# A change to a kernel

A Trainium2 kernel in Tile for eight cores. Each change is traced through the code before it is run; then its result is given, and at the end why.

## The inputs

From the reference program:

~~~python
D_MODEL = 1024
BATCH = 1
SEQ = 512
DEPTH = 1
CHUNK = 64
QUERY_BLOCK = 128
HEAD_DIM = 64
SB_HEADS = 8
RW_HEADS = 8
BRANCH_WIDTH = 512
N_BRANCHES = 2
DECAY_LORA = 64
ICLR_LORA = 64
GATE_LORA = 160
D_FF = 2816
CONV_WIDTH = 3
NORM_EPS = 1e-6
GN_EPS = 64e-5
SB_COLS = 3 * BRANCH_WIDTH
RW_COLS = 3 * BRANCH_WIDTH + DECAY_LORA + ICLR_LORA + GATE_LORA
GATE_COLS = N_BRANCHES * D_MODEL
IN_COLS = SB_COLS + RW_COLS + GATE_COLS
kernel_name = "stickbreak_rwkv7_gated_hybrid"
_drawn_inputs = setup_float32
def setup_float32(seed: int = 0) -> dict:
    key = jax.random.key(0)
    ks = jax.random.split(key, 26)
    L = DEPTH
    def nrm(k, shape, scale):
        return scale * jax.random.normal(k, shape, jnp.float32)
    def gain(k, shape):
        return 1.0 + 0.02 * jax.random.normal(k, shape, jnp.float32)
    return {
        "x": jax.random.normal(ks[0], (BATCH, SEQ, D_MODEL), jnp.float32),
        "attn_norm_g": gain(ks[1], (L, D_MODEL)),
        "w_in": nrm(ks[2], (L, D_MODEL, IN_COLS), D_MODEL ** -0.5),
        "q_norm_g": gain(ks[3], (L, HEAD_DIM)),
        "k_norm_g": gain(ks[4], (L, HEAD_DIM)),
        "rwkv_shift_mu": jax.random.uniform(ks[5], (L, RW_COLS), jnp.float32),
        "decay_base": jax.random.uniform(ks[6], (L, BRANCH_WIDTH), jnp.float32, minval=-6.0, maxval=1.0),
        "decay_up": nrm(ks[7], (L, DECAY_LORA, BRANCH_WIDTH), 0.5 * DECAY_LORA ** -0.5),
        "iclr_base": jax.random.uniform(ks[8], (L, BRANCH_WIDTH), jnp.float32, minval=-1.0, maxval=1.0),
        "iclr_up": nrm(ks[9], (L, ICLR_LORA, BRANCH_WIDTH), 0.5 * ICLR_LORA ** -0.5),
        "out_gate_up": nrm(ks[10], (L, GATE_LORA, BRANCH_WIDTH), GATE_LORA ** -0.5),
        "key_k": 0.85 + 0.02 * jax.random.normal(ks[11], (L, BRANCH_WIDTH), jnp.float32),
        "key_a": gain(ks[12], (L, BRANCH_WIDTH)),
        "bonus_rk": nrm(ks[13], (L, RW_HEADS, HEAD_DIM), 0.1),
        "group_norm_w": gain(ks[14], (L, BRANCH_WIDTH)),
        "group_norm_b": nrm(ks[15], (L, BRANCH_WIDTH), 0.02),
        "branch_gate_b": nrm(ks[16], (L, N_BRANCHES, D_MODEL), 0.02),
        "w_branch": nrm(ks[17], (L, N_BRANCHES, BRANCH_WIDTH, D_MODEL), BRANCH_WIDTH ** -0.5),
        "w_out": nrm(ks[18], (L, D_MODEL, D_MODEL), D_MODEL ** -0.5),
        "ffn_norm_g": gain(ks[19], (L, D_MODEL)),
        "w_ffn_up": nrm(ks[20], (L, D_MODEL, 2 * D_FF), D_MODEL ** -0.5),
        "ffn_conv_w": nrm(ks[21], (L, CONV_WIDTH, 2 * D_FF), CONV_WIDTH ** -0.5),
        "ffn_conv_b": nrm(ks[22], (L, 2 * D_FF), 0.02),
        "w_ffn_down": nrm(ks[23], (L, D_FF, D_MODEL), D_FF ** -0.5),
    }
def setup_float32(seed=0):
    import zlib
    import numpy as np
    out = dict(_drawn_inputs(seed))
    spreads = {}
    factors = {'attn_norm_g': 3.549,
     'q_norm_g': 200.0,
     'k_norm_g': 200.0,
     'decay_up': 7.688,
     'key_k': 200.0,
     'key_a': 8.0,
     'group_norm_w': 185.15,
     'group_norm_b': 191.933,
     'branch_gate_b': 8.0,
     'ffn_norm_g': 21.847,
     'ffn_conv_b': 22.493}
    for name, (base, spread) in spreads.items():
        noise = np.random.default_rng([zlib.crc32(name.encode()), seed]).standard_normal(out[name].shape)
        drawn = base * np.exp(spread * noise) if base else spread * noise
        out[name] = __import__('jax').numpy.asarray(drawn.astype(out[name].dtype))
    for name, factor in factors.items():
        out[name] = (out[name] * factor).astype(out[name].dtype)
    return out
def setup_inputs():
    return {k: jnp.asarray(v).astype(jnp.bfloat16) for k, v in setup_float32(0).items()}
~~~

## The kernel

This version passes the check below. Parts that the changes do not touch are left out, as marked.

~~~python
from contextlib import ExitStack
import numpy as np
import ml_dtypes
import concourse.bass as bass
import concourse.tile as tile
from concourse import mybir
GROUPS = [list(range(8))]
AF = mybir.ActivationFunctionType
ALU = mybir.AluOpType
BF = mybir.dt.bfloat16
F32 = mybir.dt.float32
NORM_EPS = 1e-6
GN_EPS = 64e-5
DECAY_SCALE = float(np.exp(-0.5))
NEG = -1.0e30
WARM0 = 7
WARM0B = 9
WARM1 = 4
WARM2 = 2
WARM3 = 1
ORDER = """
r_wa r_k r_ksh r_u r_r r_n r_v s_qkP r_E s_qkA r_A1 s_pg0:0
# ... lines 23 to 76 left out
def kernel(tc, ins, outs):
    nc = tc.nc
    V, A, G, T = nc.vector, nc.scalar, nc.gpsimd, nc.tensor
    mm = T.matmul
# ... lines 81 to 83 left out
    NCT = ctab.shape[1]
    NC1 = coff["EARLY"]
    with ExitStack() as es:
        P = es.enter_context(tc.sbuf_pool(name="sb", bufs=1))
        WK = es.enter_context(tc.sbuf_pool(name="wk", bufs=2))
        es2 = ExitStack()
        PR = es2.enter_context(tc.psum_pool(name="pr", bufs=4))
        PB = es2.enter_context(tc.psum_pool(name="pb", bufs=3))
        es.enter_context(tc.manual_schedule(engines={mybir.EngineType.Activation, mybir.EngineType.SP, mybir.EngineType.PE, mybir.EngineType.DVE, mybir.EngineType.Pool}))
        def ps(name):
            return PR.tile([128, 512], F32, name=name, tag="bank")
        def pl(name):
            return PR.tile([128, 512], F32, name=name, tag="long", bufs=1)
        def pb(name):
            return PB.tile([128, 512], F32, name=name, tag="bank")
        def copy2(i, out, in_):
            if i == 0:
                V.tensor_copy(out=out, in_=in_)
            else:
                A.copy(out, in_)
        xs = P.tile([64, 1024], BF, name="xs")
        nc.sync.dma_start(out=xs[:], in_=ins["x"][0])
        rg8 = P.tile([8, 128], BF, name="rg8")
        nc.sync.dma_start(out=rg8[:], in_=ins["attn_norm_g"][0].rearrange("(k p) -> k p", p=128))
        ct = P.tile([128, NC1], BF, name="ct")
        nc.sync.dma_start(out=ct[:], in_=cdram[:, 0:NC1])
        ct2 = P.tile([128, NCT - NC1], BF, name="ct2")
        def C(n):
            o, w = coff[n]
            return ct[:, o:o + w] if o < NC1 else ct2[:, o - NC1:o - NC1 + w]
        ident = C("ident")
        wi = ins["w_in"][0].rearrange("(k p) c -> p k c", p=128)
        mu = ins["rwkv_shift_mu"]
        w_wa = P.tile([128, 8, 128], BF, name="w_wa")
        nc.sync.dma_start(out=w_wa[:], in_=wi[:, :, 3072:3200])
        rb = P.tile([4, 128], BF, name="rb")
        ra = P.tile([10, 64], BF, name="ra")
        w_rw = P.tile([128, 3, 8, 64], BF, name="w_rw")
        dup_w = P.tile([128, 64], BF, name="dup_w")
        nc.sync.dma_start(out=ra[0:3, :], in_=mu[0, 0:1536].rearrange("(i c) -> i c", i=3)[:, bass.ds(pid * 64, 64)])
        rows = ("decay_base", "iclr_base", "key_k", "key_a", "bonus_rk", "group_norm_w", "group_norm_b")
        one = P.tile([128, 512], BF, name="one")
        G.memset(one[:], 1.0)
        G.memset(rb[:], 0.0)
        epsn = P.tile([128, 1], F32, name="epsn")
        G.memset(epsn[:], NORM_EPS)
        H = P.tile([128, 8, 8, 64], BF, name="H", tag="H")
# ... lines 131 to 136 left out
        epsg = P.tile([128, 1], F32, name="epsg")
        G.memset(epsg[:], GN_EPS)
        rst = P.tile([128, 256], F32, name="rst")
        G.memset(rst[:], 1.0)
        G.memset(rst[:].rearrange("p (c t) -> p c t", t=64)[:, :, 0:1], 0.0)
        zero = P.tile([128, 128], BF, name="zero")
        G.memset(zero[:], 0.0)
        zero128 = zero[:]
        for i in range(7):
            G.dma_start(out=ra[3 + i:4 + i, :], in_=ins[rows[i]][0, 0:1, :] if i == 4 else ins[rows[i]][0:1, :])
        pwm = pl("pwm")
        for i in range(WARM0):
# ... lines 149 to 151 left out
        junk = P.tile([64, 1024], BF, name="junk", tag="nla")
        ss = P.tile([64, 1], F32, name="ss")
        ss2 = P.tile([64, 2], F32, name="ss2")
# ... lines 155 to 157 left out
        rs1 = P.tile([64, 1], F32, name="rs1")
# ... lines 159 to 161 left out
        hn = P.tile([64, 1024], BF, name="hn", tag="nlb")
# ... lines 163 to 165 left out
        cG = P.tile([128, 8], F32, name="cG")
        V.tensor_copy(out=cG[:], in_=pg8[:].bitcast(BF)[:, 0:8])
        hl = P.tile([128, 8, 64], BF, name="hl")
# ... lines 169 to 172 left out
        def gather(cc, dst, src, make):
            for i in range(2):
                ks = slice(4 * i, 4 * i + 4)
                make(ks)
                inc = cc.remote_dma_broadcast_einops(dst[:, :, ks, :].rearrange("p r k t -> p r (k t)"), src[:, ks, :].rearrange("p k t -> p (k t)"), remote_sem=cc.sems[i], repeat="R p f -> S p R f")
                cc.wait_inc(cc.sems[i], inc, acquire=[dst[:, :, ks, :]])
        gather(cc1, H, hl, lambda ks: V.tensor_tensor(hl[:, ks], ptb[:, ks], cG[:, ks].unsqueeze(2).to_broadcast([128, 4, 64]), ALU.mult))
        es1.close()
        def hold(tile_ap, src_ap):
            G.tensor_copy(out=tile_ap, in_=src_ap)
# ... lines 183 to 188 left out
        OB = P.tile([128, 8, 64], BF, name="OB")
# ... lines 190 to 193 left out
        xT = P.tile([128, 8, 64], BF, name="xT")
# ... lines 195 to 199 left out
        cB = P.tile([128, 4], F32, name="cB")
        V.tensor_copy(out=cB[:], in_=pc[:].bitcast(BF)[:, 0:4])
        omB = P.tile([128, 3], F32, name="omB")
        V.tensor_scalar(omB[:], cB[:, 0:3], -1.0, 1.0, ALU.mult, ALU.add)
        qkg = P.tile([128, 1], F32, name="qkg")
        V.tensor_copy(out=qkg[:], in_=cB[:, 3:4])
        V.tensor_scalar(qkg[0:64, :], cB[0:64, 3:4], 0.125, None, ALU.mult)
        w_sb = P.tile([128, 8, 128], BF, name="w_sb")
# ... lines 208 to 210 left out
        w_g = P.tile([128, 8, 128], BF, name="w_g")
        nc.sync.dma_start(out=w_g[:], in_=wi[:, :, 3200:3328])
        w_vg = P.tile([128, 8, 96], BF, name="w_vg")
        nc.sync.dma_start(out=w_vg[:, :, 0:64], in_=wi[:, :, bass.ds(pid * 64 + 1024, 64)])
        nc.sync.dma_start(out=w_vg[:, :, 64:96], in_=wi[:, :, 3328:3360])
        w_pg = P.tile([128, 2, 8, 128], BF, name="w_pg")
        for i in range(2):
            nc.sync.dma_start(out=w_pg[:, i], in_=wi[:, :, bass.ds(pid * 128 + (3360 + 1024 * i), 128)])
        ogu = P.tile([128, 2, 64], BF, name="ogu")
        nc.sync.dma_start(out=ogu[:, 0, :], in_=ins["out_gate_up"][0, 0:128, :])
        nc.sync.dma_start(out=ogu[64:96, 1, :], in_=ins["out_gate_up"][0, 128:160, :])
        rc = P.tile([34, 128], BF, name="rc")
# ... lines 223 to 227 left out
        for i in range(3):
            n = 128 if i < 2 else 96
            for t in range(3):
                nc.sync.dma_start(out=rc[10 + i * 6 + 2 * t:12 + i * 6 + 2 * t, 0:n], in_=cw[t, :, bass.ds(pid * 352 + 128 * i, n)])
            nc.sync.dma_start(out=rc[28 + 2 * i:30 + 2 * i, 0:n], in_=cbb[0, :, bass.ds(pid * 352 + 128 * i, n)])
        w_br = P.tile([128, 8, 1024], BF, name="w_br", tag="w_br")
        for n in range(2):
            nc.sync.dma_start(out=w_br[64 * n:64 * n + 64], in_=ins["w_branch"][0, n].rearrange("(h c) d -> c h d", c=64))
        w_o = P.tile([128, 8, 1024], BF, name="w_o", tag="w_o")
        nc.sync.dma_start(out=w_o[:], in_=ins["w_out"][0].rearrange("(k p) d -> p k d", p=128))
        w_up = P.tile([128, 2, 8, 352], BF, name="w_up")
# ... lines 239 to 241 left out
        w_dn = P.tile([128, 3, 1024], BF, name="w_dn")
        nc.sync.dma_start(out=w_dn[:, 0:2, :], in_=ins["w_ffn_down"][0, 0:256, :].rearrange("(k p) d -> p k d", p=128))
        nc.sync.dma_start(out=w_dn[0:96, 2, :], in_=ins["w_ffn_down"][0, 256:352, :])
        def proj_full(dst, w):
            for k in range(8):
                mm(dst, w[:, k, :], H[:, :, k, :], start=k == 0, stop=k == 7)
        def proj_packed(dst, w):
            for k in range(8):
                for h in range(2):
                    mm(dst[64 * h:64 * h + 64, 0:256], w[:, k, :], H[:, 4 * h:4 * h + 4, k, :], start=k == 0, stop=k == 7)
        j2 = lambda t: t[:].rearrange("p (j t) -> p j t", j=2)
        c4 = lambda t: t[:].rearrange("p j (c t) -> p (j c) t", t=64)
        def two(ap, n):
            return ap.unsqueeze(1).to_broadcast([128, 2, n])
        def v256(p):
            return p[:].rearrange("p (j c) -> p j c", j=2)
        def v128(p, o=0):
            return p[:, o:o + 256].rearrange("p (j c) -> p j c", j=2)
        cA = P.tile([128, 10], F32, name="cA")
        MU_R, MU_K, MU_V, DB, IB, KK, KA, BRK, GW, GB = [cA[:, i:i + 1] for i in range(10)]
        omA = P.tile([128, 3], F32, name="omA")
        omKA = P.tile([128, 1], F32, name="omKA")
# ... lines 264 to 273 left out
        def r_wa():
            pwa = [ps("pwa0"), ps("pwa1")]
            a = WK.tile([128, 513], F32, name="shf", tag="shf")
            G.memset(a[:, 0:1], 0.0)
            r.xwa = P.tile([128, 512], BF, name="xwa")
# ... lines 279 to 282 left out
            for h in range(2):
                c = slice(256 * h, 256 * h + 256)
                A.activation(a[:, 256 * h + 1:256 * h + 257], pwa[h][:, 0:256], AF.Copy, scale=cB[:, 0:1])
                V.scalar_tensor_tensor(r.xwa[:, c], pwa[h][:, 0:256], omB[:, 0:1], a[:, c], ALU.mult, ALU.add)
            for h in range(2):
                c = slice(256 * h, 256 * h + 256)
                A.activation(r.xwa[0:64, c], r.xwa[0:64, c], AF.Tanh)
        def r_k():
            r.pk = ps("prk")
            proj_packed(r.pk, w_rw[:, 1])
        def shift_a(pp, i):
            a = WK.tile([128, 257], F32, name="shp", tag="shp")
            G.memset(a[0:64, 0:1], 0.0)
            A.activation(a[:, 1:257], pp[:, 0:256], AF.Copy, scale=cA[:, i:i + 1])
            A.activation(a[64:128, 0:1], pp[0:64, 255:256], AF.Copy, scale=cA[0:64, i:i + 1])
            return a
        def shift_v(pp, i, a, out):
            V.scalar_tensor_tensor(out, pp[:, 0:256], omA[:, i:i + 1], a[:, 0:256], ALU.mult, ALU.add)
        def r_ksh():
            a = WK.tile([128, 257], F32, name="shp", tag="shp")
            G.memset(a[0:64, 0:1], 0.0)
            V.tensor_scalar(a[:, 1:257], r.pk[:, 0:256], MU_K, None, ALU.mult)
            V.tensor_scalar(a[64:128, 0:1], r.pk[0:64, 255:256], cA[0:64, 1:2], None, ALU.mult)
            r.xk = P.tile([128, 256], F32, name="xk", tag="xk")
            shift_v(r.pk, 1, a, r.xk[:])
        def r_u():
# ... lines 309 to 314 left out
            r.sg = P.tile([128, 256], F32, name="sg", tag="sg")
            A.activation(r.sg[:], pu[:, 0:256], AF.Sigmoid, bias=DB)
            r.ic = P.tile([128, 256], F32, name="ic")
            A.activation(r.ic[:], pic[:, 0:256], AF.Sigmoid, bias=IB)
            r.ls = P.tile([128, 256], F32, name="ls", tag="ls")
            V.tensor_tensor_scan(r.ls[:], rst[:], r.sg[:], 0.0, ALU.mult, ALU.add)
            r.lm = P.tile([128, 256], F32, name="lm", tag="lm")
            V.tensor_tensor(r.lm[:], r.ls[:], r.sg[:], ALU.subtract)
            r.ksq = P.tile([128, 256], BF, name="ksq")
            A.activation(r.ksq[:], r.xk[:], AF.Square, scale=KK)
            A.preload_act_table_set(SET6)
        def r_r():
            r.pr = ps("prr")
            proj_packed(r.pr, w_rw[:, 0])
        def r_n():
            pn = ps("pn")
            mm(pn[:, 0:256], C("bd"), r.ksq[:], start=True, stop=True)
            r.rn = P.tile([128, 256], F32, name="rn", tag="rn")
            V.tensor_scalar(r.rn[:], pn[:, 0:256], 1e-24, None, ALU.max)
        def r_v():
            r.pv = pb("prv")
            proj_packed(r.pv, w_rw[:, 2])
        def r_E():
            A.activation(r.rn[:], r.rn[:], AF.Ln)
            A.activation(r.rn[:], r.rn[:], AF.Exp, scale=-0.5)
            E1 = P.tile([128, 256], F32, name="E1")
            E2 = P.tile([128, 256], F32, name="E2")
            E3 = P.tile([128, 256], F32, name="E3", tag="E3")
# ... lines 343 to 346 left out
            r.xr = P.tile([128, 256], F32, name="xr")
            kk = P.tile([128, 256], F32, name="kk", tag="kk")
            V.scalar_tensor_tensor(kk[:], r.xk[:], KK, r.rn[:], ALU.mult, ALU.mult)
            r.AR = P.tile([128, 2, 256], BF, name="AR")
            r.Bt = P.tile([128, 2, 128], BF, name="Bt")
            r.Kt = P.tile([128, 2, 128], BF, name="Kt")
            r.Bh = P.tile([128, 2, 128], BF, name="Bh")
            r.Kh = P.tile([128, 2, 128], BF, name="Kh")
            bb = P.tile([128, 256], F32, name="bb", tag="bb")
# ... lines 356 to 358 left out
            fk = P.tile([128, 256], F32, name="fk", tag="fk")
            G.tensor_scalar(fk[:], r.ic[:], KA, omKA[:], ALU.mult, ALU.add)
            r.k2 = P.tile([128, 256], F32, name="k2")
# ... lines 362 to 364 left out
        def r_E2():
            V.tensor_tensor(r.AR[:, :, 128:256], j2(r.xr), j2(r.E2), ALU.mult)
            V.tensor_tensor(r.Kt[:], j2(r.k2), j2(r.E1), ALU.mult)
        def r_X():
            a = shift_a(r.pv, 2)
            r.xv = P.tile([128, 256], BF, name="xv")
            shift_v(r.pv, 2, a, r.xv[:])
        def r_G():
            E4 = r.E2[:].rearrange("p (c t) -> p c t", t=64)[:, :, 63:64]
            e4b = E4.to_broadcast([128, 4, 64])
            G.tensor_tensor(c4(r.Bh), c4(r.Bt), e4b, ALU.mult)
            G.tensor_tensor(c4(r.Kh), c4(r.Kt), e4b, ALU.mult)
            e4s = P.tile([64, 8], F32, name="e4s")
            for h in range(2):
                G.tensor_copy(out=e4s[:, 4 * h:4 * h + 4], in_=E4[64 * h:64 * h + 64, :, 0])
            r.Dg = P.tile([64, 8, 64], BF, name="Dg")
            G.tensor_tensor(r.Dg[:], ident[0:64, 0:64].unsqueeze(1).to_broadcast([64, 8, 64]), e4s[:].unsqueeze(2).to_broadcast([64, 8, 64]), ALU.mult)
            r.rk = P.tile([128, 256], BF, name="rk")
            G.tensor_tensor(r.rk[:], r.xr[:], r.k2[:], ALU.mult)
# ... lines 384 to 386 left out
        def r_A1():
            pa = [pl("pa0"), ps("pa1")]
            for j in range(2):
                for h in range(2):
                    hs = slice(64 * h, 64 * h + 64)
                    mm(pa[h][:, 128 * j:128 * j + 128], r.AR[hs, j, 0:128], r.Bt[hs, j, :], start=True, stop=True)
            for j in range(2):
                for h in range(2):
                    hs = slice(64 * h, 64 * h + 64)
                    mm(pa[h][:, 256 + 128 * j:384 + 128 * j], r.Bt[hs, j, :], r.AR[hs, j, 0:128], start=True, stop=True)
            msk = C("sl8su8").rearrange("p (u c) -> p u c", u=2).unsqueeze(2).to_broadcast([128, 2, 2, 128])
            for h in range(2):
                n8 = P.tile([128, 2, 2, 128], BF, name="n8%d" % h, tag="n8%d" % h)
                V.tensor_tensor(n8[:], pa[h][:].rearrange("p (u j c) -> p u j c", u=2, j=2), msk, ALU.mult)
                it = P.tile([128, 2, 128], BF, name="it%d" % h)
# ... lines 402 to 404 left out
        def r_nb():
            for h in (1, 0):
                nt = P.tile([128, 2, 128], BF, name="nt%d" % h)
                V.tensor_tensor(nt[:], v128(r.pb[h], 256), two(C("su64iu64")[:, 0:128], 128), ALU.mult)
                gt = P.tile([128, 2, 128], BF, name="gt%d" % h)
                G.tensor_tensor(gt[:], nt[:], two(ident, 128), ALU.subtract)
                r.GT[h] = gt
        def r_A2():
            p = [ps("pb%d" % h) for h in range(2)]
            for j in range(2):
                for h in range(2):
                    hs = slice(64 * h, 64 * h + 64)
                    mm(p[h][:, 128 * j:128 * j + 128], r.Bt[hs, j, :], r.AR[hs, j, 128:256], start=True, stop=True)
            for h in range(2):
                nb = P.tile([128, 2, 128], BF, name="nb%d" % h)
                V.tensor_tensor(nb[:], v128(p[h]), two(C("su64iu64")[:, 128:256], 128), ALU.mult)
                r.NB[h] = nb
        def r_nk():
            p = [ps("pkm%d" % h) for h in range(2)]
            for j in range(2):
                for h in range(2):
                    hs = slice(64 * h, 64 * h + 64)
                    mm(p[h][:, 256 * j:256 * j + 256], r.Kt[hs, j, :], r.AR[hs, j, :], start=True, stop=True)
            for h in range(2):
                nk = P.tile([128, 2, 256], BF, name="nk%d" % h)
                V.tensor_tensor(nk[:], B2(p[h][:]), two(C("su64iu64"), 256), ALU.mult)
                r.NK[h] = nk
        r.IS, r.X4T, r.IQ, r.X, r.Z = [[None] * 2 for _ in range(5)]
        def r_s(h):
            p = ps("s%d" % h)
            v = v256(p)
            n8 = r.N8[h]
            for j in range(2):
                mm(v[:, j, 0:128], n8[:, 1, j, :], n8[:, 0, j, :], start=True, stop=True)
                mm(v[:, j, 128:256], n8[:, 0, j, :], n8[:, 1, j, :], start=True, stop=True)
            t = P.tile([128, 2, 256], BF, name="is%d" % h, tag="is%d" % h)
            V.tensor_tensor(t[:].rearrange("p j (u c) -> p (j u) c", u=2), p[:].rearrange("p (a c) -> p a c", c=128), ident.unsqueeze(1).to_broadcast([128, 4, 128]), ALU.add)
            r.IS[h] = t
        def r_q(h):
# ... lines 444 to 450 left out
            iq = P.tile([128, 2, 128], BF, name="iq%d" % h)
            V.tensor_tensor(iq[:], v[:, :, 128:256], two(C("ident2"), 128), ALU.add)
            x4 = P.tile([128, 2, 128], BF, name="x4%d" % h)
            A.copy(x4[:], v[:, :, 0:128])
            r.X4T[h], r.IQ[h] = x4, iq
        def r_x8(h):
            p = ps("x8%d" % h)
            v = v256(p)
            for j in range(2):
                mm(v[:, j, 0:128], r.X4T[h][:, j, :], r.IQ[h][:, j, :], start=True, stop=True)
                mm(v[:, j, 128:256], r.IQ[h][:, j, :], r.X4T[h][:, j, :], start=True, stop=True)
            x = P.tile([128, 2, 256], BF, name="x8%d" % h, tag="x8%d" % h)
            V.tensor_copy(out=x[:, :, 0:128], in_=v[:, :, 0:128])
            A.copy(x[:, :, 128:256], v[:, :, 128:256])
            r.X[h] = x
        def r_tok():
# ... lines 467 to 474 left out
            r.Vt = P.tile([128, 2, 128], BF, name="Vt")
            A.copy(r.Vt[:], v)
            r.Rt = [P.tile([128, 2, 128], BF, name="Rt%d" % h) for h in range(2)]
            for h in range(2):
                A.copy(r.Rt[h][:, :, 0:64], patb[:, :, 64 * h:64 * h + 64])
        def r_z(m, h):
            p = ps("z%d" % h)
            v = v128(p)
            for j in range(2):
                mm(v[:, j, :], r.GT[h][:, j, :], r.X[h][:, j, 0:128], start=True, stop=True)
            z = P.tile([128, 2, 128], BF, name="z%d_%d" % (m, h))
            V.tensor_copy(out=z[:], in_=v)
            r.Z[h] = z
        def r_x(m, h):
# ... lines 489 to 492 left out
            for j in range(2):
                if not last:
                    mm(v[:, j, 0:128], C("ident2"), x[:, j, 0:128], start=True, stop=False)
                    mm(v[:, j, 0:128], x[:, j, 128:256], r.Z[h][:, j, :], start=False, stop=True)
                mm(v[:, j, 128:256], C("ident2"), x[:, j, 128:256], start=True, stop=False)
                mm(v[:, j, 128:256], r.Z[h][:, j, :], x[:, j, 128:256], start=False, stop=True)
            y = P.tile([128, 2, 256], BF, name="x%d_%d" % (m, h))
            if last:
                V.tensor_tensor(y[:, :, 128:256], v[:, :, 128:256], two(C("m%d" % m)[:, 128:256], 128), ALU.mult)
            else:
                for u in (slice(0, 128), slice(128, 256)):
                    V.tensor_tensor(y[:, :, u], v[:, :, u], two(C("m%d" % m)[:, u], 128), ALU.mult)
            r.X[h] = y
        def r_av():
            pp = ps("pav")
            for h in range(2):
                v = B2(pp[:, 128 * h:128 * h + 128])
                for j in range(2):
                    mm(v[:, j, :], r.NK[h][:, j, 0:128], r.Vt[:, j, 64 * h:64 * h + 64], start=True, stop=True)
            for h in range(2):
                A.copy(r.Rt[h][:, :, 64:128], B2(pp[:, 128 * h:128 * h + 128]))
        def r_tk():
            pp = ps("ptm")
            tk = P.tile([128, 2, 2, 128], BF, name="tk")
            v = pp[:].bitcast(BF)[:, 0:512].rearrange("p (a j c) -> p a j c", a=2, j=2)
            for a, src in ((0, r.Bh), (1, r.Kh)):
                for j in range(2):
                    T.transpose(v[:, a, j, :], src[:, j, :], ident)
            V.tensor_copy(out=tk[:], in_=v)
            r.Bk, r.Kk = tk[:, 0], tk[:, 1]
        r.Q, r.Er, r.WP = [[None] * 2 for _ in range(3)]
        def r_qq(h):
            p = ps("qq%d" % h)
            v = v128(p)
            for j in range(2):
                mm(v[:, j, :], r.X[h][:, j, 128:256], r.Rt[h][:, j, :], start=True, stop=True)
            q = P.tile([128, 2, 128], BF, name="q%d" % h)
            V.tensor_copy(out=q[:], in_=v)
            r.Q[h] = q
        def r_ee(h):
            p = ps("ee%d" % h)
            v = v128(p)
            for j in range(2):
                mm(v[:, j, :], ident, r.Rt[h][:, j, :], start=True, stop=False)
                mm(v[:, j, :], r.GT[h][:, j, :], r.Q[h][:, j, :], start=False, stop=True)
            e = P.tile([128, 2, 128], BF, name="e%d" % h)
            V.tensor_copy(out=e[:], in_=v)
            r.Er[h] = e
        def r_wp(h):
            p = ps("wp%d" % h)
            v = v128(p)
            for j in range(2):
                mm(v[:, j, :], ident, r.Q[h][:, j, :], start=True, stop=False)
                mm(v[:, j, :], r.X[h][:, j, 128:256], r.Er[h][:, j, :], start=False, stop=True)
            w = P.tile([128, 2, 128], BF, name="wp%d" % h)
            V.tensor_copy(out=w[:], in_=v)
            r.WP[h] = w
        r.pm = [None] * 2
        r.MT, r.GG = [None] * 2, [None] * 2
        def r_kv():
            r.pm = [ps("mg0"), ps("mg1")]
            for i in range(4):
                h, j = i // 2, i % 2
                for c in range(2):
                    cs = slice(64 * c, 64 * c + 64)
                    o = 256 + 64 * i
                    mm(r.pm[c][0:64, o:o + 64], r.Kk[cs, j, 64 * h:64 * h + 64], r.Vt[cs, j, 64 * h:64 * h + 64], start=i == 0, stop=True, skip_group_check=True)
        def r_mg():
            for i in range(4):
                h, j = i // 2, i % 2
                for c in range(2):
                    cs = slice(64 * c, 64 * c + 64)
                    p = r.pm[c]
                    mm(p[0:64, 64 * i:64 * i + 64], r.WP[h][cs, j, 0:64], r.Bk[cs, j, 64 * h:64 * h + 64], start=False, stop=True, skip_group_check=True)
            for i in range(4):
                h, j = i // 2, i % 2
                for c in range(2):
                    cs = slice(64 * c, 64 * c + 64)
                    p = r.pm[c]
                    o = 256 + 64 * i
                    mm(p[0:64, o:o + 64], r.Bk[cs, j, 64 * h:64 * h + 64], r.WP[h][cs, j, 64:128], start=False, stop=True, skip_group_check=True)
            for c in range(2):
                p = r.pm[c]
                mt = P.tile([64, 4, 64], BF, name="mt%d" % c)
                gg = P.tile([64, 4, 64], F32, name="gg%d" % c, tag="bb" if c == 0 else "fk")
# ... lines 578 to 580 left out
        def r_y1():
            r.py = pl("py")
            for h in range(2):
                hs = slice(64 * h, 64 * h + 64)
                for j in range(2):
                    mm(r.py[hs, 128 * j:128 * j + 128], r.Vt[:, j, hs], r.NK[h][:, j, 128:256], start=j == 0, stop=True, skip_group_check=True)
        def r_qt():
# ... lines 588 to 593 left out
            r.QT = P.tile([64, 512], BF, name="QT", tag="qks")
            V.tensor_copy(out=r.QT[:], in_=pq[0:64, :])
            for h in range(2):
                hs = slice(64 * h, 64 * h + 64)
                for j in range(2):
                    mm(r.py[hs, 128 * j:128 * j + 128], r.WP[h][:, j, 64:128], r.NB[h][:, j, :], start=False, stop=True, skip_group_check=True)
        r.St = [None] * 8
        def r_ch(ch):
            i, c = ch // 2, ch % 2
            t = P.tile([64, 64], BF, name="st%d" % (ch + 1))
            if ch == 0:
                V.tensor_copy(out=t[:], in_=r.GG[0][:, 0, :])
            else:
                p = ps("chain")
                mm(p[0:64, 0:64], r.MT[c][:, i, :], r.St[ch][:], start=True, stop=True)
# ... lines 609 to 611 left out
            if nx > 0:
                h, j, c = nx // 4, (nx // 2) % 2, nx % 2
                hs = slice(64 * h, 64 * h + 64)
                mm(r.py[hs, 128 * j + 64 * c:128 * j + 64 * c + 64], r.St[nx][:], r.QT[:, 64 * nx:64 * nx + 64], start=False, stop=True, skip_group_check=True)
        def r_bo():
            brkm = P.tile([128, 128], BF, name="brkm")
            G.tensor_scalar(brkm[:], C("bd"), BRK, None, ALU.mult)
            pbo = ps("pbo")
            mm(pbo[:, 0:256], brkm[:], r.rk[:], start=True, stop=True)
            r.t1 = P.tile([128, 256], F32, name="t1", tag="lm")
            V.tensor_tensor(r.t1[:], pbo[:, 0:256], r.xv[:], ALU.mult)
            r.t2 = P.tile([128, 256], F32, name="t2", tag="rn")
            G.tensor_scalar(r.t2[:], r.t1[:], GB, None, ALU.add)
            G.tensor_tensor(r.t2[:], r.t2[:], s.gate[:], ALU.mult)
        def r_fin():
# ... lines 627 to 629 left out
            ysq = P.tile([128, 256], BF, name="ysq")
# ... lines 631 to 634 left out
            rg = P.tile([128, 256], F32, name="rg", tag="sg")
            A.activation(rg[:], pv[:, 0:256], AF.Ln, scale=1.0 / 64, bias=epsg[:])
            A.activation(rg[:], rg[:], AF.Exp, scale=-0.5)
            yn = P.tile([128, 256], F32, name="yn", tag="kk")
            V.tensor_tensor(rg[:], rg[:], s.gwg[:], ALU.mult)
            V.tensor_tensor(yn[:], r.py[:, 0:256], rg[:], ALU.mult)
            r.orw = P.tile([128, 512], BF, name="orw")
            for h in range(2):
                hs = slice(64 * h, 64 * h + 64)
                V.tensor_tensor(r.orw[64:128, 256 * h:256 * h + 256], yn[hs, :], r.t2[hs, :], ALU.add)
        def up_branch(n):
            ns = slice(64 * n, 64 * n + 64)
            for oc in range(8):
                for k in range(8):
                    mm(r.ups[n][:, oc, :], w_br[ns, k, 128 * oc:128 * oc + 128], OB[ns, k, :], start=oc == 0 and k == 0, stop=True, skip_group_check=True)
        def r_up():
            r.ups = [ps("up%d" % n)[:].rearrange("p (c t) -> p c t", c=8) for n in range(2)]
            pw2 = ps("pw2")
            for i in range(WARM3):
                mm(pw2[:], one[:, 0:128], one[:], start=True, stop=True)
            up_branch(0)
        def r_prs():
            V.tensor_tensor(r.prs[:], r.ups[0], GA[0][:], ALU.mult)
        def r_eg():
            p = r.pg1
            eg = P.tile([128, 512], F32, name="eg", tag="ug")
            V.tensor_scalar(eg[:], p[:], s.cC[:, 9:10], -80.0, ALU.add, ALU.max)
            A.activation(eg[:], eg[:], AF.Exp, scale=-1.0)
            A.activation(eg[:], eg[:], AF.Ln, bias=1.0)
            A.activation(s.gsd[1][:], eg[:].rearrange("p (r t) -> p r t", r=8), AF.Exp, scale=-1.0)
        def proj_half(dst, w, half):
            for k in range(4 * half, 4 * half + 4):
                mm(dst, w[:, k, :], H[:, :, k, :], start=k == 0, stop=k == 7)
        def s_qkP():
            s.pqk = pb("pqk")
            proj_full(s.pqk[:], w_sb)
        def s_qkA():
            s.qks = P.tile([128, 512], BF, name="qks", tag="qks")
            A.activation(s.qks[:], s.pqk[:], AF.Square)
            s.qk0 = P.tile([128, 512], F32, name="qk0")
            A.activation(s.qk0[:], s.pqk[:], AF.Copy, scale=qkg[:])
        def s_nrm():
            pms = pb("pms")
            mm(pms[:], C("bd"), s.qks[:], start=True, stop=True)
            s.qr = P.tile([128, 512], F32, name="qr", tag="qr")
            A.activation(s.qr[:], pms[:], AF.Ln, scale=1.0 / 64, bias=epsn[:])
            A.activation(s.qr[:], s.qr[:], AF.Exp, scale=-0.5)
        def s_qT():
            s.qT = P.tile([64, 512], BF, name="qT")
            G.tensor_tensor(s.qT[:], s.qk0[0:64, :], s.qr[0:64, :], ALU.mult)
        def s_kT():
            s.kT = P.tile([64, 512], BF, name="kT")
            G.tensor_tensor(s.kT[:], s.qk0[64:128, :], s.qr[64:128, :], ALU.mult)
        def shift_full(pp, rows, c, out):
            a = WK.tile([128, 513], F32, name="shf", tag="shf")
            b = WK.tile([128, 512], F32, name="shg", tag="shg", bufs=1)
            G.memset(a[rows, 0:1], 0.0)
            A.activation(a[rows, 1:513], pp[rows, :], AF.Copy, scale=cB[rows, c:c + 1])
            A.activation(b[rows, :], pp[rows, :], AF.Copy, scale=omB[rows, c:c + 1])
            G.tensor_tensor(out, a[rows, 0:512], b[rows, :], ALU.add)
        def s_vg(half):
            if half == 0:
                s.pg1 = pb("pg1")
            proj_half(s.pg1[0:96, :], w_vg, half)
            if half == 1:
                s.vTs = P.tile([64, 512], BF, name="vTs", tag="vTs")
                A.copy(s.vTs[:], s.pg1[0:64, :])
                s.xg1 = P.tile([128, 512], F32, name="xg1", tag="xg1")
                shift_full(s.pg1, slice(64, 96), 2, s.xg1[64:96, :])
        def s_g(half):
            if half == 0:
                s.pg0 = pb("pg0")
            proj_half(s.pg0[:], w_g, half)
            if half == 1:
                s.xg0 = P.tile([128, 512], F32, name="xg0", tag="xg0")
                shift_full(s.pg0, slice(0, 128), 1, s.xg0[:])
        def s_vS():
            pvs = pb("pvs")
            pvv = pvs[:].bitcast(BF)[:, 0:256].rearrange("p (s c) -> p s c", s=4)
            for st in range(4):
                T.transpose(pvv[:, st, :], s.vTs[:, 128 * st:128 * st + 128], ident[0:64, 0:64])
            s.vS = P.tile([128, 4, 64], BF, name="vS")
            A.copy(s.vS[:], pvv)
        def s_zz():
            s.za, s.zb, s.zc = pb("za"), pb("zb"), pb("zc")
            s.zT = [s.za[:], s.zb[:, 0:384], s.zc[:, 0:256], s.zb[:, 384:512]]
            for b in range(4):
                mm(s.zT[b], s.kT[:, 128 * b:128 * b + 128], s.qT[:, 128 * b:512], start=b < 3, stop=True, skip_group_check=b == 3)
                mm(s.zT[b][:, 0:128], ident, C("maskneg"), start=False, stop=True, skip_group_check=True)
            s.tri = P.tile([128, 128], F32, name="tri")
            G.tensor_copy(out=s.tri[:], in_=C("ntri"))
            s.nones = P.tile([128, 128], F32, name="nones")
            G.memset(s.nones[:], -1.0)
        def s_sp():
            A.preload_act_table_set(SET24)
            na = P.tile([128, 512], F32, name="nla", tag="nla")
            nb = P.tile([128, 512], F32, name="nlb", tag="nlb")
            ncc = P.tile([128, 256], F32, name="nlc")
            A.activation(nb[:], s.zb[:], AF.Softplus)
            A.activation(ncc[:], s.zc[:, 0:256], AF.Softplus)
            A.activation(na[:], s.za[:], AF.Softplus)
            s.nl = [na[:], nb[:, 0:384], ncc[:], nb[:, 384:512]]
        def s_C(i):
            nl = s.nl
            if i == 0:
                s.u1 = P.tile([128, 256], F32, name="u1s")
                s.u0 = P.tile([128, 384], F32, name="u0s")
                G.tensor_tensor(s.u1[:, 128:256], nl[2][:, 128:256], nl[3], ALU.add)
                G.tensor_copy(out=s.u1[:, 0:128], in_=nl[2][:, 0:128])
                G.tensor_tensor(s.u0[:, 128:384], nl[1][:, 128:384], s.u1[:], ALU.add)
                G.tensor_copy(out=s.u0[:, 0:128], in_=nl[1][:, 0:128])
            b, w, src = [(3, 0, nl[3]), (2, 1, nl[3]), (2, 0, nl[2]), (1, 1, s.u1[:]), (1, 0, nl[1]), (0, 0, nl[0]), (0, 1, s.u0[:])][i]
            mm(s.zT[b][:, 128 * w:], s.nones[:] if w else s.tri[:], src, start=False, stop=True, skip_group_check=True)
        def s_e():
            wa = P.tile([128, 512], BF, name="wa", tag="x80")
            wb = P.tile([128, 512], BF, name="wb", tag="x81")
            wc = P.tile([128, 256], BF, name="wc")
            A.activation(wb[:], s.zb[:], AF.Exp)
            A.activation(wc[:], s.zc[:, 0:256], AF.Exp)
            A.activation(wa[:], s.za[:], AF.Exp)
            A.preload_act_table_set(SET6)
            s.wT = [wa[:], wb[:, 0:384], wc[:], wb[:, 384:512]]
        def s_av():
            po = pb("po")
            for b in range(4):
                mm(po[0:64, 128 * b:512], s.vS[:, b, :], s.wT[b], start=b == 0, stop=b == 3)
            s.osb = P.tile([64, 512], BF, name="osb", tag="vTs")
            V.tensor_copy(out=s.osb[:], in_=po[0:64, :])
        def s_cc():
            pcc = ps("pcc")
            T.transpose(pcc[:].bitcast(BF)[:, 0:34], rc[:], ident[0:34, 0:34])
            s.cC = P.tile([128, 34], F32, name="cC")
            V.tensor_copy(out=s.cC[:], in_=pcc[:].bitcast(BF)[:, 0:34])
            s.hb = P.tile([128, 2], F32, name="hb")
            V.tensor_scalar(s.hb[:], s.cC[:, 8:10], 0.5, None, ALU.mult)
            s.gsl = P.tile([128, 2, 512], BF, name="gsl")
            s.gsd = [P.tile([128, 8, 64], BF, name="gsd%d" % n, tag="gsd%d" % n) for n in range(2)]
            r.prs = P.tile([128, 8, 64], BF, name="prs")
        def gate_out(n, p):
            A.activation(s.gsl[:, n, :], p[:], AF.Tanh, scale=0.5, bias=s.hb[:, n:n + 1])
            G.tensor_scalar(s.gsd[n][:], s.gsl[:, n, :].rearrange("p (r t) -> p r t", r=8), 0.5, 0.5, ALU.mult, ALU.add)
        def s_pg0(half):
            if half == 0:
                s.ppg0 = pb("ppg0")
            proj_half(s.ppg0[:], w_pg[:, 0], half)
            if half == 1:
                s.ug = P.tile([128, 512], F32, name="ug", tag="ug")
                A.copy(s.ug[:], s.ppg0[:])
        def s_t0():
            A.preload_act_table_set(SET0)
            t0 = P.tile([128, 512], BF, name="t0")
            A.activation(t0[:], s.xg0[:], AF.Tanh, scale=0.5)
            t1g = P.tile([128, 512], BF, name="t1g")
            A.activation(t1g[64:96, :], s.xg1[64:96, :], AF.Tanh, scale=0.5)
            gate_out(0, s.ug)
            s.sg0 = P.tile([128, 512], BF, name="sg0")
            s.sg1 = P.tile([128, 512], BF, name="sg1")
            G.tensor_scalar(s.sg0[:], t0[:], 0.5, 0.5, ALU.mult, ALU.add)
            G.tensor_scalar(s.sg1[64:96, :], t1g[64:96, :], 0.5, 0.5, ALU.mult, ALU.add)
        def s_gate():
            pgt = pb("pgt")
            for h in range(2):
                o = pgt[64 * h:64 * h + 64, 0:256]
                mm(o, ogu[:, 0, :], s.sg0[:, 256 * h:256 * h + 256], start=True, stop=False)
                mm(o, ogu[64:96, 1, :], s.sg1[64:96, 256 * h:256 * h + 256], start=False, stop=True)
            s.gate = P.tile([128, 256], F32, name="gate", tag="E3")
            V.tensor_copy(out=s.gate[:], in_=pgt[:, 0:256])
            s.gwg = P.tile([128, 256], F32, name="gwg", tag="ls")
            G.tensor_scalar(s.gwg[:], s.gate[:], GW, None, ALU.mult)
        GA = [P.tile([128, 8, 64], BF, name="GA%d" % n) for n in range(2)]
        def x_O():
            r.cc = es3.enter_context(tc.collective(replica_groups=GROUPS, shared_outs=[OB[:], GA[0][:], GA[1][:]], sems=4))
            send(0, OB[0:64], s.osb[:].rearrange("p (r t) -> p r t", r=8), "R p S t -> S p R t")
        def send(i, dst, src, pat):
            inc = r.cc.remote_dma_broadcast_einops(dst, src, remote_sem=r.cc.sems[i], rearrange=pat)
            r.cc.wait_inc(r.cc.sems[i], inc, acquire=[dst])
        es3 = ExitStack()
        def x_R():
            send(1, OB[64:128], r.orw[64:128, :].rearrange("p (r t) -> p r t", r=8), "R p S t -> S p R t")
        def x_G(n):
            send(2 + n, GA[n][:], s.gsd[n][:], "R p S f -> S p R f")
            if n == 1:
                es3.close()
        steps = {f.__name__: f for f in (r_wa, r_k, r_ksh, r_u, r_r, r_n, r_v, r_E, r_E2, r_X, r_G, r_A1, r_nb, r_A2, r_nk, r_s, r_q, r_x8, r_tok, r_z, r_x, r_av, r_tk, r_qq, r_ee, r_wp, r_kv, r_mg, r_y1, r_qt, r_ch, r_bo, r_fin, r_up, r_prs, r_eg, s_qkP, s_qkA, s_nrm, s_qT, s_kT, s_vg, s_g, s_vS, s_zz, s_sp, s_C, s_e, s_av, s_cc, s_pg0, s_t0, s_gate, x_O, x_R, x_G)}
        for step in ORDER.split():
            name, *args = step.split(":")
            steps[name](*[int(a) for a in args])
        cC = s.cC
        pr = P.tile([128, 8, 64], BF, name="pr", tag="gsd")
        mx = P.tile([128, 8, 64], BF, name="mx", tag="xk")
        up_branch(1)
        p2 = [ps("p2"), ps("p2")]
        x2 = P.tile([128, 8, 64], F32, name="x2", tag="qr")
        xsq = P.tile([128, 8, 64], BF, name="xsq", tag="n80")
        for g in range(2):
            gs = slice(4 * g, 4 * g + 4)
            V.tensor_tensor(pr[:, gs], r.ups[1][:, gs], GA[1][:, gs], ALU.mult)
            V.tensor_tensor(mx[:, gs], pr[:, gs], r.prs[:, gs], ALU.add)
            for i in range(2):
                for oc in range(4 * i, 4 * i + 4):
                    for k in range(4 * g, 4 * g + 4):
                        mm(p2[i][:, 64 * (oc % 4):64 * (oc % 4) + 64], w_o[:, k, 128 * oc:128 * oc + 128], mx[:, k, :], start=oc % 4 == 0 and k == 0, stop=True, skip_group_check=True)
        for i in range(2):
            gs = slice(4 * i, 4 * i + 4)
            V.tensor_tensor(x2[:, gs], p2[i][:, 0:256].rearrange("p (c t) -> p c t", c=4), xT[:, gs], ALU.add)
            A.activation(xsq[:, gs], x2[:, gs], AF.Square)
        pm = ps("pm")
        for k in range(8):
            mm(pm[:, 0:64], C("ones"), xsq[:, k, :], start=k == 0, stop=k == 7)
        r2 = P.tile([128, 64], F32, name="r2")
        A.activation(r2[:], pm[:, 0:64], AF.Ln, scale=1.0 / 1024, bias=epsn[:])
        A.activation(r2[:], r2[:], AF.Exp, scale=-0.5)
        A.preload_act_table_set("silu_and_others")
        x2g = P.tile([128, 8, 64], F32, name="x2g", tag="xg0")
        V.tensor_tensor(x2g[:], x2[:], cC[:, 0:8].unsqueeze(2).to_broadcast([128, 8, 64]), ALU.mult)
        h2 = P.tile([128, 8, 64], BF, name="h2", tag="n81")
        H2 = P.tile([128, 8, 8, 64], BF, name="H2", tag="H")
        with tc.collective(replica_groups=GROUPS, shared_outs=[H2[:]], sems=2) as cc2:
            gather(cc2, H2, h2, lambda ks: V.tensor_tensor(h2[:, ks], x2g[:, ks], r2[:].unsqueeze(1).to_broadcast([128, 4, 64]), ALU.mult))
        x2b = P.tile([128, 8, 64], BF, name="x2b", tag="is0")
        A.copy(x2b[:], x2[:])
        pxt = ps("pxt")
        pxv = pxt[:].bitcast(BF)
        for k in range(8):
            T.transpose(pxv[0:64, 128 * k:128 * k + 128], x2b[:, k, :], ident)
        x2t = P.tile([64, 1024], BF, name="x2t", tag="xg1")
        V.tensor_copy(out=x2t[:], in_=pxv[0:64, :])
        pwm = ps("pwm2")
        for i in range(WARM1):
            mm(pwm[:], x2b[:, 0:2, :].rearrange("p k t -> p (k t)"), one[:], start=True, stop=True)
        es2.close()
        PF = es.enter_context(tc.psum_pool(name="pf", bufs=6))
        PD = es.enter_context(tc.psum_pool(name="pd", bufs=2))
        act = P.tile([128, 3, 512], BF, name="act")
        pf = [[PF.tile([128, 512], F32, name="pf", tag="f") for hf in range(2)] for i in range(3)]
        part = P.tile([128, 4, 1024], BF, name="part", tag="w_br")
        fins = [P.tile([64, 8, 256], BF, name="fin%d" % q) for q in range(4)]
        res = P.tile([64, 8, 128], BF, name="res")
        ex = P.tile([128, 4, 8, 128], BF, name="ex", tag="w_o")
        sh = [P.tile([128, 128], BF, name="sh%d" % q) for q in range(4)]
        def up(hh, i, hf, ks):
            n = 128 if i < 2 else 96
            c = 256 * hh
            for k in ks:
                mm(pf[i][hf][0:n, c:c + 256], w_up[:, hf, k, 128 * i:128 * i + n], H2[:, 4 * hh:4 * hh + 4, k, :], start=k == 0, stop=k == 7)
        cc = es.enter_context(tc.collective(replica_groups=GROUPS, shared_outs=[ex[:], res[:]] + [f[:] for f in fins], sems=9))
        inc = cc.remote_dma_broadcast_einops(res[:], x2t[:], remote_sem=cc.sems[8], rearrange="R (S p) (f n) -> S (p f) R n", sizes={"S": 8, "f": 8})
        cc.wait_inc(cc.sems[8], inc, acquire=[res[:]])
        for i, hf in ((0, 0), (0, 1), (1, 0)):
            up(0, i, hf, range(4))
        def ffn(hh, i):
            c = 256 * hh
            n = 128 if i < 2 else 96
            uu = [None] * 2
            for hf in range(2):
                p = pf[i][hf]
                up(hh, i, hf, range(4 if hh == 0 and 2 * i + hf < 3 else 0, 8))
                c0 = 10 + 6 * i + hf
                u = WK.tile([128, 256], F32, name="u%d" % hf, tag="u%d" % hf)
                A.activation(u[0:n, :], p[0:n, c:c + 256], AF.Identity, scale=cC[0:n, c0 + 4:c0 + 5], bias=cC[0:n, 28 + 2 * i + hf:29 + 2 * i + hf])
                for d in (1, 2):
                    lo = d if hh == 0 else 0
                    V.scalar_tensor_tensor(u[0:n, lo:256], p[0:n, c + lo - d:c + 256 - d], cC[0:n, c0 + 4 - 2 * d:c0 + 5 - 2 * d], u[0:n, lo:256], ALU.mult, ALU.add)
                uu[hf] = u
            sl = WK.tile([128, 256], F32, name="sl", tag="sl")
            A.activation(sl[0:n, :], uu[0][0:n, :], AF.Silu)
            G.tensor_tensor(act[0:n, i, c:c + 256], sl[0:n, :], uu[1][0:n, :], ALU.mult)
        def down(q, fq=None):
            for c in range(2):
                if c == 1 and fq is not None:
                    finish(fq)
                p = (PD if q < 2 else PF).tile([128, 512], F32, name="pd", tag="d" if q < 2 else "f")
                cs = slice(512 * c, 512 * c + 512)
                ts = slice(128 * q, 128 * q + 128)
                for i in range(3):
                    n = 128 if i < 2 else 96
                    mm(p[:], act[0:n, i, ts], w_dn[0:n, i, cs], start=i == 0, stop=i == 2)
                copy2(c, part[:, q, cs], p[:])
            inc = 0
            for o in range(2):
                os = slice(64 * o, 64 * o + 64)
                inc += cc.remote_dma_broadcast_einops(ex[os, q], part[os, q], remote_sem=cc.sems[q], rearrange="R (S p) (f n) -> S (p f) R n", sizes={"S": 8, "f": 8})
            cc.wait_inc(cc.sems[q], inc, acquire=[ex[:, q]])
        def finish(q):
            p = (PD if q < 2 else PF).tile([128, 512], F32, name="pd", tag="d" if q < 2 else "f")
            for r in range(8):
                mm(p[:, 0:128], ident, ex[:, q, r, :], start=r == 0, stop=r == 7)
            for o in range(2):
                os = slice(64 * o, 64 * o + 64)
                V.tensor_tensor(sh[q][os, :], p[os, 0:128], res[:, 2 * q + o, :], ALU.add)
            fin = fins[q][:]
            inc = cc.remote_dma_broadcast_einops(fin, sh[q][:], remote_sem=cc.sems[4 + q], repeat="R (p e) n -> S p R (e n)", sizes={"e": 2})
            cc.wait_inc(cc.sems[4 + q], inc, acquire=[fin])
            for o in range(2):
                t0 = 128 * q + 64 * o
                nc.sync.dma_start(out=outs[0][0, t0:t0 + 64, :].rearrange("(r t) (f n) -> (t f) r n", r=8, f=4), in_=fins[q][32 * o:32 * o + 32])
        for i in range(3):
            ffn(0, i)
        ffn(1, 0)
        ffn(1, 1)
        down(0)
        ffn(1, 2)
        down(1, 0)
        down(2)
        finish(1)
        down(3)
        finish(2)
        finish(3)
~~~

## The check

Each version is built for the chip and then run in the instruction-level simulator with its race detector on. The run must end, and the outputs must be finite and agree with the reference within bounds. A version can fail by a data race, a semaphore race, a deadlock, NaN or inf, wrong values, a read of memory that it has not written, or a refusal by the build. The simulator fills memory that was never written with NaN and refuses most reads of bytes that still belong to an earlier tile. Tile gives a tile its slot at its first write; tiles of one tag take their slots in the order in which the code first writes them, while other ready work may be reordered; a deadlock over slots is found when the kernel is built.

## Change 1, to the kernel above

~~~diff
--- before.py
+++ after.py
@@ -900,16 +900,22 @@
             A.activation(sl[0:n, :], uu[0][0:n, :], AF.Silu)
             G.tensor_tensor(act[0:n, i, c:c + 256], sl[0:n, :], uu[1][0:n, :], ALU.mult)
         def down(q, fq=None):
-            for c in range(2):
-                if c == 1 and fq is not None:
+            ts = slice(128 * q, 128 * q + 128)
+            ps = [(PD if q < 2 else PF).tile([128, 512], F32, name="pd", tag="d" if q < 2 else "f") for c in range(2)]
+            def part_mm(c, i):
+                n = 128 if i < 2 else 96
+                mm(ps[c][:], act[0:n, i, ts], w_dn[0:n, i, 512 * c:512 * c + 512], start=i == 0, stop=i == 2)
+            if fq is None:
+                order = [(c, i) for c in range(2) for i in range(3)]
+            else:
+                order = [(0, 0), (0, 1), (1, 0), (1, 1), None, (0, 2), (1, 2)]
+            for o in order:
+                if o is None:
                     finish(fq)
-                p = (PD if q < 2 else PF).tile([128, 512], F32, name="pd", tag="d" if q < 2 else "f")
-                cs = slice(512 * c, 512 * c + 512)
-                ts = slice(128 * q, 128 * q + 128)
-                for i in range(3):
-                    n = 128 if i < 2 else 96
-                    mm(p[:], act[0:n, i, ts], w_dn[0:n, i, cs], start=i == 0, stop=i == 2)
-                copy2(c, part[:, q, cs], p[:])
+                    continue
+                part_mm(*o)
+                if o[1] == 2:
+                    copy2(o[0], part[:, q, 512 * o[0]:512 * o[0] + 512], ps[o[0]][:])
             inc = 0
             for o in range(2):
                 os = slice(64 * o, 64 * o + 64)
~~~

### Trace

**Step 1. Hunks, in order.** The diff has one hunk, all inside `down`.
- `ts = slice(128 * q, 128 * q + 128)` moves out of the loop; same value.
- `ps = [... for c in range(2)]` requests both PSUM tiles up front, tag `"d"` in `PD` (bufs=2) for q<2, tag `"f"` in `PF` (bufs=6) for q≥2. It shadows the outer helper `ps` within `down`.
- `part_mm(c, i)` issues one of the six matmuls, with `act[0:n, i, ts]` and `w_dn[0:n, i, 512c:512c+512]`.
- `order`: c-major when `fq is None`; otherwise (0,0), (0,1), (1,0), (1,1), `finish(fq)`, (0,2), (1,2).
- `copy2` into `part[:, q, ...]` runs after each i=2 matmul.
- The removed lines are the old loop, in which `finish(fq)` stood between a complete c=0 (matmuls and copy) and the start of c=1.
- The sends and `cc.sems[q]` are unchanged.

**Step 2. Names and operands.** Does the shadowed `ps` break a later use? Inside `down`, only `part_mm` and the `copy2` line use it, and both index the list. `finish` has its own `p`. The list comprehension's `c` is local to it. The loop variable `o` is reused by `for o in range(2)` after the order loop has ended, and `inc = 0` still precedes the sends. For i=2, n is 96, so `act[0:96, 2, ts]` meets `w_dn[0:96, 2, ...]`, the rows loaded from 256:352. Each output is 512 fp32 columns, one 2 KiB bank, which the Trainium skill's PSUM page gives as the limit for one matmul output. The operands are legal and the shapes match.

**Step 3. Accumulation flags.** Can interleaving the two groups of `down(1, 0)` spoil the sums? The matmuls are (0,0) start, (0,1), (1,0) start, (1,1), then (0,2) stop and (1,2) stop. The Trainium skill's PSUM page says a `first_mm` clears bits over the bank that holds its own output, on the quadrants written. `ps[0]` and `ps[1]` are two live tiles of 2 KiB each, hence two banks, so the start of (1,0) leaves the bits of c=0 alone. The arithmetic is sound if the tiles hold their slots throughout, and that condition is what needs testing.

**Step 4. Slots in the first trip, `down(0)`.** `fq` is None, so the order is (0,0), (0,1), (0,2), copy by VectorE, (1,0), (1,1), (1,2), copy by ScalarE. A tile takes its slot at its first write, so requesting both early costs nothing here. Tile d#0 takes PD slot 0 and d#1 takes slot 1. Their last readers are the two `copy2` instructions: `V.tensor_copy` for c=0 and `A.copy` for c=1. Neither depends on anything after `down(0)`. Both slots become free.

**Step 5. Slots in the middle trip, `down(1, 0)`.** Here q=1, so `PD` and tag `"d"` apply again.
- (0,0) first-writes d#2. It needs d#0's slot, freed by the VectorE copy of `down(0)`. It takes slot 0.
- (0,1) accumulates into d#2.
- (1,0) first-writes d#3. It needs d#1's slot, freed by the ScalarE copy. It takes slot 1.
- (1,1) accumulates into d#3.
- `finish(0)`: `p = (PD if q < 2 else PF).tile(...)` with q=0 chooses `PD`, tag `"d"`. Its first write is `mm(p[:, 0:128], ident, ex[:, q, r, :], start=r == 0, ...)` at r=0. This is d#4, and it needs a third slot, or one of the two back.

Who gives one back? Slot 0 is held by d#2 until `copy2(0, part[:, 1, 0:512], ps[0][:])`. That copy reads the finished sum, so it waits for (0,2). Slot 1 is held by d#3 until `copy2(1, ...)`, which waits for (1,2). Both matmuls are written after `finish(0)`.

**Step 6. Can TensorE reach (0,2) before d#4's first write?** The question is whether the cycle closes or (0,2) may move forward. The kernel enters `tc.manual_schedule(engines={... PE, DVE, Pool})` on `es`, with all five engines named, and that context is still open here: only `es1`, `es2` and `es3` are closed earlier. The instruction order of TensorE is therefore the written one. The hand-arranged `ORDER` string and the warm-up matmuls rely on the same thing. The matmuls of `finish(0)` stand before (0,2) on that queue. The Trainium skill's TensorE page adds that only LDWEIGHTS is pulled ahead, while MATMULs stay in program order, so the hardware offers no escape either.

The cycle is: d#4's first matmul waits for a release of d#2 or d#3; that release waits for `copy2`; `copy2` waits for (0,2) or (1,2); those stand behind d#4's first matmul on TensorE.

**Step 7. Does the old order have the same count?** Old `down(1, 0)`: c=0 tile d#2 in slot 0, three matmuls and its copy; then `finish(0)` first-writes d#3 in slot 1, freed by `down(0)`'s second copy. The c=1 tile d#4 then takes slot 0, freed by c=0's copy, which was already issued. At most two tiles were open at once. The new order opens three with bufs=2. The pool cannot grow, because `PF` with 6 banks and `PD` with 2 fill all eight.

**Step 8. The remaining trips.** `down(2)` and `down(3)` have `fq` None and use tag `"f"` with six slots. Their tiles take over slots of the `pf` tiles, whose last readers are the activations and `scalar_tensor_tensor` of `ffn(1, i)`, all written earlier. `finish(1)` uses `PD` with no second open pair around it, while `finish(2)` and `finish(3)` use `PF`. None of these adds a cycle.

**Step 9. Other data.** `part[:, 1]` is fully written by the two copies before both sends read it, and `ex[:, 0]` is acquired by `down(0)`'s `wait_inc` before `finish(0)`. `act[:, 2, 128:256]` comes from `ffn(0, 2)`, long before. No race or unwritten read appears.

**Step 10. Weighing.** One fault stands: in `down(1, 0)`, three live tiles of tag `"d"` compete for two slots, and the only releases lie behind the waiting matmul on the same ordered engine. It does not depend on timing. The forecast is a deadlock over slots, found when the kernel is built. The only doubt is whether the builder might advance (0,2) past `finish(0)`, which the manual schedule speaks against.

Verdict before the run: it deadlocks (chance of passing: 6 in 100).

### Result

The version deadlocked.

~~~text
concourse.bass_interp.DeadlockException: Deadlock detected!
Tile pd_1403 (needed by I-1404, InstMatmult from kernel.py::927) is waiting for a slot of tag 'd' of pool 'pd' (bufs=2); all of that tag's slots are held by pd_1397, pd_1398.
If the tiles on a line above must be live at the same time, raise bufs= for their tag or give some of them another tag.
Core 0, ins I-1405, InstMatmult from kernel.py::927 deadlocked waiting for instruction I-1404, InstMatmult from kernel.py::927 to start in instruction I-1405
Core 0, ins I-1406, InstMatmult from kernel.py::927 deadlocked waiting for instruction I-1405, InstMatmult from kernel.py::927 to start in instruction I-1406
Core 0, ins I-1412, InstTensorTensor from kernel.py::930 deadlocked waiting for instruction I-1411, InstMatmult from kernel.py::927 to complete in instruction I-1412
Core 0, ins I-1413, InstTensorTensor from kernel.py::930 deadlocked waiting for instruction I-1411, InstMatmult from kernel.py::927 to complete in instruction I-1413
Core 0, ins I-1413, InstTensorTensor from kernel.py::930 deadlocked waiting for instruction I-1412, InstTensorTe
~~~

## Trying a fix

Steps 5 and 6 found it: `pd_1403`, needed by I-1404 of `finish(0)` at line 927, is their d#4; `pd_1397` and `pd_1398` are d#2 and d#3. Line 930 holds its waiting adds; the message is cut there. `down(1, 0)` needs its pair outside tag `d`.

~~~diff
--- before.py
+++ after.py
@@ -902,5 +902,5 @@
         def down(q, fq=None):
             ts = slice(128 * q, 128 * q + 128)
-            ps = [(PD if q < 2 else PF).tile([128, 512], F32, name="pd", tag="d" if q < 2 else "f") for c in range(2)]
+            ps = [(PD if q < 1 else PF).tile([128, 512], F32, name="pd", tag="d" if q < 1 else "f") for c in range(2)]
             def part_mm(c, i):
                 n = 128 if i < 2 else 96
~~~

The pair of `down(1, 0)` takes two of six `f` slots. Those slots come from `pf` tiles whose last readers stand in `ffn(1, i)`, all written before it. `finish(0)` then takes a `d` slot that the copies of `down(0)` release. The interleaving and the eight banks stay as they are. The added demand on `f` is two tiles, released by copies that are written before `down(2)`. Sends and semaphores are untouched, so only a fault hidden by the deadlock remains a risk. Chance of passing: 93 in 100.

The patched version passed the check.

The run confirms that the patched order builds and passes; the patched version was not run on a chip. The patch cures the fault and keeps the interleaving of `down(1, 0)`. What it gives up is independence from tag `f`: the pair now waits for slots that readers of `pf` tiles release. No other place needs mending, since `down(0)`, `down(2)` and `down(3)` have `fq` None and fill and copy each tile in turn.

## Why change 1 failed

The deciding rule comes from the pool and the written order: a third live tile of a tag with two slots must wait for a release, and that release may not depend on work behind the waiting instruction on the same ordered engine.

Before the change, c=0 was summed and copied before `finish(fq)`, and c=1 was first written after it, so at most two `"d"` tiles were open.

On a chip. The build stops while the instructions are being ordered, so no program exists and nothing reaches a chip.

The trace in hindsight. The forecast was right. Step 5 decided it by counting the open tiles, and step 6 closed the cycle by queue order. Step 6 read `tc.manual_schedule` as holding TensorE to the written order, an inference about the builder that the message bears out and that settles step 10's only doubt. The patched version passed with the same interleaving once its pair had slots elsewhere, which agrees with the count. No decisive step rested on left-out lines.

To carry over. When a change splits an accumulation so that its PSUM tiles stay open across a call, count the open tiles of that tag plus the tile the call first-writes against bufs=, and check whether the releasing copies depend on matmuls placed after the call on the same ordered engine.
